# A change to a kernel

A Trainium2 kernel in raw Bass. Each change is traced through the code before it is run; then its result is given, and at the end why.

## The inputs

From the reference program:

~~~python
D_MODEL = 1024
BATCH = 1
SEQ = 256
DEPTH = 1
D_MIX = D_MODEL
D_LRU = D_MIX // 2
D_ATTN = D_MIX - D_LRU
N_LRU_BLOCKS = 8
LRU_BLOCK = D_LRU // N_LRU_BLOCKS
CONV_WIDTH = 4
LRU_C = 8.0
N_HEADS = 8
HEAD_DIM = D_ATTN // N_HEADS
MOBA_BLOCK = 256
MOBA_TOPK = 3
Q_CHUNK = 32
REL_BUCKETS = 32
REL_MAX_DIST = 128
N_GROUPS = 4
EXPERTS_PER_GROUP = 8
N_EXPERTS = N_GROUPS * EXPERTS_PER_GROUP
EXPERT_TOPK = 2
D_EXPERT = 256
MOE_ROWS = 128
LN_EPS = 1e-5
DEEPNORM_ALPHA = (2.0 * DEPTH) ** 0.25
DEEPNORM_BETA = (8.0 * DEPTH) ** -0.25
N_MOD = 6
D_IN_PROJ = 2 * D_LRU + 3 * D_ATTN
DEPTH_2 = 4
N_MIXERS = 3
N_SUB = 3
NORM_EPS = 1e-6
D_FF = 2816
MACARON_W = 0.5
N_A = (DEPTH_2 + 2) // 3
N_B = (DEPTH_2 + 1) // 3
N_C = DEPTH_2 // 3
N_A_VRES = max(N_A - 1, 0)
RW_HEAD = 64
RW_HEADS = D_MODEL // RW_HEAD
RW_DECAY_LORA = max(32, int(round(1.8 * D_MODEL ** 0.5 / 32)) * 32)
RW_AAA_LORA = max(32, int(round(1.8 * D_MODEL ** 0.5 / 32)) * 32)
RW_GN_EPS = 64e-5
MB_GROUPS = 8
def setup_inputs(seed=0):
    out = dict(first_inputs(seed))
    for name, value in second_inputs(seed + 1).items():
        if name != "x":
            out[name + "_2"] = value
    return out
def setup_inputs(seed=0):
    import zlib
    import numpy as np
    out = dict(_drawn_inputs(seed))
    spreads = {}
    factors = {'b_ada': 3.141,
     'conv_b': 7.651,
     'w_gate_a': 2.778,
     'b_gate_a': 8.0,
     'b_gate_x': 8.0,
     'norm_lru_g': 8.0,
     'norm_attn_g': 8.0,
     'b_router_group': 8.0,
     'b_router_expert': 26.595,
     'rw_w1_2': 8.0,
     'rw_w2_2': 8.0,
     'rw_a0_2': 6.151,
     'rw_k_k_2': 3.685,
     'rw_k_a_2': 3.339,
     'rw_ln_w_2': 5.434,
     'rw_ln_b_2': 8.0,
     'rw_v0_2': 64.0,
     'rw_v1_2': 21.52,
     'mb_conv_b_2': 7.457,
     'mb_D_2': 3.614,
     'mb_norm_g_2': 4.056,
     'sw_q_norm_2': 8.0,
     'sw_k_norm_2': 8.0,
     'sw_sinks_2': 64.0,
     'rw_v2_2': 8.0}
    for name, (base, spread) in spreads.items():
        noise = np.random.default_rng([zlib.crc32(name.encode()), seed]).standard_normal(out[name].shape)
        drawn = base * np.exp(spread * noise) if base else spread * noise
        out[name] = jnp.asarray(drawn.astype(out[name].dtype))
    for name, factor in factors.items():
        out[name] = (out[name] * factor).astype(out[name].dtype)
    return out
~~~

## The kernel

This version passes the check below. Parts that the changes do not touch are left out, as marked.

~~~python
from contextlib import ExitStack
import numpy as np
import concourse.bass as bass
from concourse import mybir
P = 128
SEQ = 256
D = 1024
KC = D // P
D_LRU, D_ATTN = 512, 512
HEADS_A, HEAD = 8, 64
REL_BUCKETS, REL_MAX_DIST = 32, 128
N_GROUPS, PER_GROUP = 4, 8
# ... lines 13 to 18 left out
LN_EPS, NORM_EPS, GN_EPS = 1e-5, 1e-6, 64e-5
ALPHA = 2.0 ** 0.25
RW_HEADS = D // HEAD
MB_INNER, MB_GROUPS, MB_STATE, MB_HEADS = 2 * D, 8, 128, 32
# ... lines 23 to 25 left out
SLOTS, UNIT = 4, 6144
LEVELS = 6
HALF = P // 2
# ... lines 29 to 48 left out
    both = np.concatenate([w1, w3], axis=1)
# ... lines 50 to 96 left out
    place, fill, last = {}, [], {}
# ... lines 98 to 111 left out
    rows, at = [], 0
    for u in range(len(fill)):
        rows.append(None if u in repeated else at)
# ... lines 115 to 179 left out
    place, at = {}, 0
# ... lines 181 to 188 left out
        at, n = place[name]
# ... lines 190 to 214 left out
    at, n = place["router_b"]
# ... lines 216 to 222 left out
    place, at = {}, 0
# ... lines 224 to 231 left out
        at, n = place[name]
# ... lines 233 to 237 left out
    row, col = i[:, None] % HALF, np.arange(HALF)[None, :]
# ... lines 239 to 268 left out
        self.sem = nc.semaphore(name).__enter__()
        self.before = 0
        self.made = 0
    def count(self, n):
        self.made += n
        return n
    def at(self, k):
        return self.before + k
# ... lines 277 to 280 left out
        self.rows, _ = stream_rows(place, fill)
# ... lines 282 to 284 left out
        at = nc.sbuf_base
# ... lines 286 to 288 left out
        at = nc.sbuf_base
# ... lines 290 to 295 left out
        at = nc.sbuf_base
# ... lines 297 to 305 left out
        self.by_token = sb("by_token", [P, 8])
# ... lines 307 to 311 left out
        self.psum = nc.alloc_psum_tensor("banks", [P, 8, 512], F32)
# ... lines 313 to 323 left out
    def const(self, name):
        at, n = const_plan()[0][name]
        return self.consts[:, at:at + n]
    def load_const(self, sync, name, dst):
        at, n = const_plan()[0][name]
# ... lines 329 to 331 left out
    def col(self, name):
        at, n = column_plan()[0][name]
        return self.cols[:, at:at + n]
    def event(self, name):
        if name not in self.names:
            self.names[name] = Event(self.nc, name)
        return self.names[name]
# ... lines 339 to 342 left out
    def load_ahead(self, sync, upto_key, upto=0, after=None):
# ... lines 344 to 360 left out
        unit, at, n, _ = self.place[key]
        pe.wait_ge(self.loaded[unit % SLOTS].sem, 16 * (unit // SLOTS + 1))
        return self.ring[:, unit % SLOTS, at:at + n]
    def used(self, pe, key, instruction, done=None):
# ... lines 365 to 383 left out
    unit, at, n, _ = core.place[key]
# ... lines 385 to 392 left out
    unit, at, n, _ = core.place[key]
# ... lines 394 to 396 left out
def weight_parts(core, b, key, slots, kcs=KC):
    unit, at, n, _ = core.place[key]
# ... lines 399 to 404 left out
def project_split(core, pe, b, key, slots, x, out, done, kcs=KC):
# ... lines 406 to 410 left out
        last = three_products(pe, out, [part[:, k, :] for part in w], [part[:, k, :] for part in x], k == 0, k == kcs - 1)
    core.used(pe, key, last, done)
def project_first_pair(core, pe, keys, slots, x, bank, arrived, done, kcs=KC, per=1):
# ... lines 414 to 440 left out
        def _(sync):
            s = core.event("stored")
            sync.dma_start(out.rearrange("(c p) t -> p c t", p=P), core.x[:]).then_inc(s.sem, s.count(16))
            sync.wait_ge(s.sem, s.at(16))
# ... lines 445 to 456 left out
        self.core, self.c_row = core, core.bufs[:, 3, D:2 * D]
# ... lines 458 to 469 left out
        at = 4 * LATER_HALVES[i // 4] + i % 4
# ... lines 471 to 477 left out
        core, part = self.core, slice(at, at + KC)
# ... lines 479 to 483 left out
    rows = [core.bufs[:, 1 + q, :] for q in range(2)]
    buckets = core.bufs[:, 0, 0:2 * SEQ]
    bank = lambda h: core.psum[:, 4 + h % 4, :]
    with core.nc.Block() as block:
        x_loaded, consts_loaded, cols_loaded = (core.event(n) for n in ("x_loaded", "consts_loaded", "cols_loaded"))
        summed, centered, squared, square_sums, root_spread = (core.event(n) for n in (
            "x_summed", "centered", "squared", "square_sum", "spread"))
# ... lines 491 to 524 left out
        def _(pool):
            pair_sums(core, pool, squares, squared, core.event("x_paired"), per=2)
# ... lines 527 to 569 left out
def pair_sums(core, pool, squares, squared, paired, per=1, offset=0, pairs=KC // 2):
# ... lines 571 to 574 left out
def token_sums(core, pe, rows, bank, arrived, summed, n=KC, per=1, first=0):
# ... lines 576 to 596 left out
        last = pe.matmul(core.psum[:, bank, 0:SEQ], core.const("ones"), rows[:, c, :], start=(c == 0), stop=(c == KC - 1))
    last.then_inc(summed.sem, summed.count(1))
def spread_tokens(core, pe, column, bank, spread, at=0):
    for t in range(2):
        last = pe.matmul(core.psum[:, bank, at + t * P:at + (t + 1) * P],
                         core.by_token[:, column + t:column + t + 1].to_broadcast([P, P]), core.const("ident"),
                         start=True, stop=True)
# ... lines 604 to 606 left out
        at = t * heads + 2 * c
        last = pe.matmul(core.psum[:, bank, at:at + 2], rows[:, c, t * P:(t + 1) * P], core.const("heads")[:, 0:P:HEAD], start=True, stop=True)
# ... lines 609 to 616 left out
def root_of_tokens(core, act, turn=0, n=2):
    scaled, rooted = core.event("scaled"), core.event("rooted")
    act.wait_ge(scaled.sem, scaled.at(turn + 1))
    act.activation(core.by_token[:, 2:2 + n], core.by_token[:, 2:2 + n], ACT.Sqrt).then_inc(rooted.sem, rooted.count(1))
def inverse_root_of_tokens(core, dve, bank, count, eps, turn=0, n=2):
    scaled, rooted, inverse = core.event("scaled"), core.event("rooted"), core.event("inverse")
# ... lines 623 to 627 left out
    def __init__(self, core, kind, squares, bank, eps=NORM_EPS, turn=0):
        self.core, self.kind, self.squares, self.bank, self.eps, self.turn = core, kind, squares, bank, eps, turn
        self.ready, self.squared, self.summed, self.spread = (core.event(n) for n in ("x_ready", "x_squared", "x_summed", "x_spread"))
# ... lines 631 to 635 left out
        core = self.core
# ... lines 637 to 671 left out
def center_stage(core, cent, squares, gain, shift, dst, mean_bank, pre=None, then=None, next_bank=6, before=None, beside=None):
    with core.nc.Block() as block:
        centered, squared, summed, spread, shifted = (
            core.event(n) for n in ("centered", "squared", "square_sum", "spread", "x_ready"))
        after = NextNorm(core, then, squares, next_bank, turn=1) if then else None
        center_paired = core.event("center_paired")
        @block.tensor
        def _(pe):
            inverse = core.event("inverse")
            token_sums(core, pe, squares[:, 0:KC:2, :], 4, center_paired, summed, n=KC // 2)
            pe.wait_ge(inverse.sem, inverse.at(1))
            spread_tokens(core, pe, 2, ROOT_BANK, spread)
            if after:
                after.on_tensor(pe)
        @block.scalar
        def _(act):
            center_on_scalar(core, act, cent, squares, centered, squared)
            root_of_tokens(core, act)
            for c in range(KC):
                apply_shift(core, act, dst, cent, shift, c, shifted)
                if c and then == "root":
                    after.square(act, c - 1)
            if then == "root":
                after.square(act, KC - 1)
                root_of_tokens(core, act, turn=1)
        @block.gpsimd
        def _(pool):
            if beside:
                beside(pool)
            pair_sums(core, pool, squares, squared, center_paired, per=2)
            if after:
                after.on_gpsimd(pool)
# ... lines 704 to 722 left out
        squared, summed, spread = (core.event(x) for x in ("squared", "square_sum", "spread"))
        @block.gpsimd
        def _(pool):
            later.load(pool, LATER_SUMS["output"][0:4])
        @block.tensor
        def _(pe):
            inverse = core.event("inverse")
            token_sums(core, pe, squares, 4, squared, summed, n=n)
            token_sums(core, pe, squares, 6, squared, summed, n=n, first=n)
            pe.wait_ge(inverse.sem, inverse.at(1))
            for q in range(2):
                spread_tokens(core, pe, 2 + 2 * q, ROOT_BANK, spread, at=q * SEQ)
        @block.scalar
        def _(act):
            for c in range(KC):
                act.activation(squares[:, c, :], rows[:, c, :], ACT.Square).then_inc(squared.sem, squared.count(1))
            root_of_tokens(core, act, n=4)
        @block.vector
        def _(dve):
            for number in LATER_SUMS["pair_norm"]:
                later.sum(dve, number)
            dve.wait_ge(summed.sem, summed.at(2))
            inverse_root_of_tokens(core, dve, 4, float(n * P), LN_EPS, n=4)
            dve.wait_ge(spread.sem, spread.at(2))
            for c in range(KC):
                dve.scalar_tensor_tensor(rows[:, c, :], rows[:, c, :], gains[c // n][:, c % n:c % n + 1],
                                         core.psum[:, ROOT_BANK, (c // n) * SEQ:(c // n + 1) * SEQ], ALU.mult, ALU.mult)
    core.end_stage()
def glu_stage(core, key, n, src, residual, ada, shift=None, early=0, pre=None, then=None, next_key=None, ahead=None):
# ... lines 752 to 759 left out
    after = NextNorm(core, then, core.buf(6), 0) if then else None
# ... lines 761 to 800 left out
        def _(sync):
            if halves:
                sync.dma_start(c_row, core.c_rows[1:2, :].to_broadcast([P, D])).then_inc(c_loaded.sem, c_loaded.count(16))
            core.load_ahead(sync, (key, n - 1))
# ... lines 805 to 965 left out
            def _(pool):
                after.on_gpsimd(pool)
# ... lines 968 to 1095 left out
    core.split_early = len(ahead[0]) if ahead else 0
# ... lines 1097 to 1112 left out
        projected, raw_copied, u_high, u_low, convolved, summed = (
            core.event(s) for s in ("projected", "raw_copied", "u_high", "u_low", "convolved", "first_sums"))
# ... lines 1115 to 1122 left out
        def _(pool):
            pool.wait_ge(rows_stored.sem, rows_stored.made)
            later.load(pool, LATER_SUMS["recurrence"])
        @block.sync
        def _(sync):
            core.load_ahead(sync, None, SLOTS - 1)
            sync.wait_ge(u_low.sem, u_low.at(KC))
            core.load_ahead(sync, ("gate_x", 0))
# ... lines 1131 to 1208 left out
def lru_stage(core, xc, y_act, out, r, i, a, th, u, bias, later):
    lam, s = core.col("lam"), core.small
    neg, pos, e, t, z, sp, c8, nc8 = (s[:, 4 * k:4 * k + 4] for k in range(8))
    with core.nc.Block() as block:
        gate_sums, sigmoids, small_exp, small_in, rates, decays, roots, root_in = (
            core.event(n) for n in ("gate_sums", "sigmoids", "small_exp", "small_in", "rates", "decays", "roots", "root_in"))
        bank = lambda g: core.psum[:, 2 * g:2 * g + 2, :].rearrange("p b (c t) -> p (b c) t", t=SEQ)
        read = core.event("rows_read")
        @block.sync
        def _(sync):
            for t in range(2):
                for h in range(HEADS_A):
                    src = bass.AP(core.scratch.tensor, h * 2 * SEQ + (SEQ - 1) - t * P, [[HEADS_A * 2 * SEQ - 1, P], [1, SEQ]])
                    sync.dma_start(bias[:, h, t, :], src).then_inc(read.sem, read.count(16))
            sync.wait_ge(read.sem, read.at(16 * 16))
        @block.tensor
        def _(pe):
            for g, key in enumerate(("gate_a", "gate_x")):
                w = core.weights(pe, (key, 0)).rearrange("p (c m) -> p c m", c=4)
                for c in range(4):
                    last = pe.matmul(bank(g)[:, c, :], w[:, c, :], xc[:, c, :], start=True, stop=True)
                core.used(pe, (key, 0), last, gate_sums)
# ... lines 1231 to 1269 left out
def attention_stage(core, heads, q, k, v, bias, out, s_buf, p_buf, pt_buf, sinks=None, beside=None):
    scale = HEAD ** -0.5
    ident = core.const("ident")
    stat = lambda h, n: core.small[:, 64 + 16 * (h % 2) + 2 * n:64 + 16 * (h % 2) + 2 * n + 2]
    bank = lambda n, h: core.psum[:, 2 * n + h % 2, :].rearrange("p (a t) -> p a t", a=2)
    with core.nc.Block() as block:
        scored, maxed, exped, normed, turned, turned_sb, attended, stored = (
# ... lines 1277 to 1279 left out
            def _(pool):
                beside(pool)
        @block.tensor
        def _(pe):
# ... lines 1284 to 1289 left out
            def turn(h):
# ... lines 1291 to 1373 left out
    after = NextNorm(core, "mean", None, 6)
# ... lines 1375 to 1380 left out
        def _(pool):
            later.load(pool, LATER_SUMS["output"][4:11])
            later.load(pool, LATER_SUMS["center"])
        @block.sync
        def _(sync):
            core.load_ahead(sync, ("w_out", KC - 1))
        @block.tensor
        def _(pe):
            project_first_pair(core, pe, keys[0:2], w_slots, (high, low), core.psum[:, 0, :], u_low, projected, per=2)
            for b in range(2, KC):
                project_split(core, pe, b, keys[b], w_slots, (high, low), y[:, b, :], projected)
            after.on_tensor(pe)
        @block.scalar
        def _(act):
            for c in range(0, KC, 2):
                act.activation(high[:, c:c + 2, :], merged[:, c:c + 2, :], ACT.Copy).then_inc(u_high.sem, u_high.count(1))
                if c in (0, 2):
                    weight_high(core, act, c // 2, keys[c // 2], w_slots, projected)
            for b in range(2, KC):
                weight_high(core, act, b, keys[b], w_slots, projected)
# ... lines 1401 to 1422 left out
def output_stage(core, key, n, rows, high, low, slots, residual, pre, next_key=None):
    y = core.psum[:, 0:4, :].rearrange("p b (c t) -> p (b c) t", t=SEQ)
    after = NextNorm(core, "root", core.buf(9), 4)
# ... lines 1426 to 1434 left out
        def _(sync):
            core.load_ahead(sync, keys[-1])
        @block.tensor
        def _(pe):
            project_first_pair(core, pe, keys[0:2], slots, (high, low), core.psum[:, 0, :], u_low, projected, kcs=n, per=2)
            for b in range(2, KC):
                project_split(core, pe, b, keys[b], slots, (high, low), y[:, b, :], projected, kcs=n)
            after.on_tensor(pe)
# ... lines 1443 to 1456 left out
        def _(pool):
            after.on_gpsimd(pool)
# ... lines 1459 to 1479 left out
def moe_stage(core, u, residual, gate):
# ... lines 1481 to 1487 left out
    at = 2 * n
# ... lines 1489 to 1517 left out
    turned = lambda j: core.psum[:, 2 + (j + 1) % 2, 0:SEQ]
# ... lines 1519 to 1521 left out
    after = NextNorm(core, "mean", None, 0)
# ... lines 1523 to 1539 left out
    with nc.Block() as block:
# ... lines 1541 to 1551 left out
        def _(sync):
            core.load_ahead(sync, ("router", 0))
            sync.dma_start(gate_c_row, core.c_rows[0:1, :].to_broadcast([P, D])).then_inc(c_loaded.sem, c_loaded.count(16))
            sync.dma_start(c_row, core.c_rows[1:2, :].to_broadcast([P, D])).then_inc(c_loaded.sem, c_loaded.count(16))
            core.load_ahead(sync, None, unit0 + N_EXPERTS)
            sync.wait_ge(index_ready.sem, index_ready.at(1))
            core.group_base = sync.value_load(core.group_index[0:1, 0:1], min_val=0, max_val=G - 1) * E + core.rows[unit0]
            core.load_ahead(sync, ("moe", units - 1))
        @block.tensor
        def _(pe):
            ident, ones = core.const("ident"), core.const("ones")
# ... lines 1563 to 1568 left out
            def weight(number, j, b, columns):
# ... lines 1570 to 1782 left out
        def _(pool):
            for i in range(2 * WINDOWS - 2):
                pool.wait_ge(y_scaled.sem, y_scaled.at(i + 1))
                rows = core.x[:, 4 * (i % 2):4 * (i % 2) + 4, :].rearrange("p c t -> p (c t)")
                pool.tensor_tensor(rows, rows, scaled_y, ALU.add).then_inc(x_added.sem, x_added.count(1))
# ... lines 1788 to 1905 left out
def first_block(core, x_in):
# ... lines 1907 to 1916 left out
    bias = core.buf(8, 2).rearrange("p (h a) t -> p h a t", h=HEADS_A)
    lru_stage(core, xc, y_act, lru_out, core.spare[:].rearrange("p (c t) -> p c t", t=SEQ), core.buf(6)[:, 0:4, :], core.buf(6)[:, 4:8, :],
              core.buf(4)[:, 0:4, :], core.buf(4)[:, 4:8, :], bias, later)
    rows = lambda x, h: x[HEAD * (h % 2):HEAD * (h % 2) + HEAD, h // 2, :]
# ... lines 1921 to 1944 left out
    center_stage(core, core.buf(1), core.buf(2), core.gain, sh2, u, 7, before=shift_sums)
    moe_stage(core, u, residual(g2), g2)
    center_stage(core, core.buf(0), core.buf(1), core.col("ln2_g"), core.col("ln2_b"), core.x, 0, first_gain, "root")
def window_projection_stage(core, rows, shift, qk, v_tok, squares, gains):
# ... lines 1949 to 1951 left out
    with core.nc.Block() as block:
        projected, u_high, u_low, v_high, v_low = (core.event(s) for s in ("projected", "u_high", "u_low", "v_high", "v_low"))
        squared, summed, scaled, rooted, inverse, spread = (
            core.event(s) for s in ("squared", "square_sum", "scaled", "rooted", "inverse", "spread"))
        heads = 24
        values = core.small[:, 256:256 + 2 * heads]
        def spread_bank(c):
            return core.psum[:, (1, 2, 3, 4, 5, 0)[c // 2], (c % 2) * SEQ:(c % 2 + 1) * SEQ]
# ... lines 1960 to 1965 left out
        def _(sync):
            core.load_ahead(sync, ("sw_v", 0))
            core.load_const(sync, "band", core.bufs[:, 7, D:D + 2 * SEQ])
# ... lines 1969 to 2052 left out
    rows = lambda x, c, h: x[HEAD * (h % 2):HEAD * (h % 2) + HEAD, c, :]
# ... lines 2054 to 2082 left out
        def _(sync):
            core.load_ahead(sync, keys[-1])
        @block.gpsimd
        def _(pool):
            for c in range(KC):
                pool.wait_ge(shifted.sem, shifted.at(c + 1))
                pool.tensor_tensor(dx[:, c, 1:], h[:, c, :SEQ - 1], h[:, c, 1:], ALU.subtract)
                pool.tensor_scalar(dx[:, c, 0:1], h[:, c, 0:1], -1.0, None, ALU.mult)\
                    .then_inc(dx_ready.sem, dx_ready.count(1))
# ... lines 2092 to 2225 left out
        at = RW_HEADS - 2 - 2 * c
        last = pe.matmul(out, slide[:, at:at + RW_HEADS], x[:, c, :], start=(c == 0), stop=(c == KC - 1))
# ... lines 2228 to 2231 left out
        last = pe.matmul(out[base:base + HEAD, c * SEQ:(c + 1) * SEQ],
                         core.const("ident")[0:RW_HEADS, h:h + 1].to_broadcast([RW_HEADS, HEAD]), by_head, start=True, stop=True)
    return last
def rwkv_scale_stage(core, n, h, dx, x_w, x_g, x_a, r, k, v, lw, a, g):
    s = core.small
    mid, end, e_mid, e_end, e_first, less_mid, plus_mid = (s[:, 16 * q:16 * q + 16] for q in range(7))
    values = s[:, 256:256 + 2 * RW_HEADS]
# ... lines 2239 to 2244 left out
    rate = -float(np.exp(-0.5))
    with core.nc.Block() as block:
# ... lines 2247 to 2249 left out
        sig = {x: core.event(x) for x in names}
# ... lines 2251 to 2256 left out
        w_bank, a_bank, g_bank, spread_bank = (lambda q: bank(q % 3)), (lambda q: bank(3 + q % 3)), (lambda q: bank(4 + q % 2)), bank
        @block.sync
        def _(sync):
            core.load_ahead(sync, None, core.place[(f"g2{n}", 1)][0] + SLOTS - 1)
            if n == 0:
                sync.wait_ge(sig["v_first_stored"].sem, sig["v_first_stored"].made)
        @block.gpsimd
        def _(pool):
            pool.memset(narrow[32:HEAD, 1, :], 0.0)
            made(pool.memset(narrow[HEAD:P, 1, :], 0.0), "padded")
# ... lines 2267 to 2384 left out
        def _(act):
# ... lines 2386 to 2405 left out
            wait(act, "scaled", 1)
# ... lines 2407 to 2427 left out
def rwkv_chunk_stage(core, r, k, v, a, b, squares, wides, tails, rest, centering):
# ... lines 2429 to 2441 left out
    scaled = core.state[:, 1, :].rearrange("p (c m) -> p c m", m=HEAD)
# ... lines 2443 to 2446 left out
    ident = core.const("ident")
# ... lines 2448 to 2461 left out
    with core.nc.Block() as block:
# ... lines 2463 to 2472 left out
        def _(pe):
# ... lines 2474 to 2495 left out
            def turn_k_and_b(n, g):
                if n:
                    wait(pe, "y_sb", through(n - 1, g))
                    wait(pe, "state_sb", through(n - 1, g))
# ... lines 2500 to 2512 left out
            def products_with_k(n, g, part):
                if part == 0:
                    wait(pe, "turned_sb", through(n, g))
# ... lines 2516 to 2663 left out
        def _(act):
            def copy(out, src, waited, count, signal):
# ... lines 2666 to 2692 left out
            def y_copies(n):
                for g in both:
                    here = lambda x: x[:, 4 * g:4 * g + 4, n * P:(n + 1) * P]
                    y = banks(g)[:, 0, :].rearrange("p (c t) -> p c t", c=4)
                    wait(act, "y_sums", through(n, g))
# ... lines 2698 to 2719 left out
        def _(pool):
            for n in range(2):
                for level in range(1, LEVELS):
                    for g in both:
                        if level == 1:
                            wait(pool, "ab_sb", through(n, g))
                        if n or level > 1:
                            wait(pool, "level_x", level_through(n, g, level) - 2)
                        done(pool.tensor_tensor(masked[g], ab_[g], above[:, level, :].unsqueeze(1).to_broadcast([P, 8, HALF]), ALU.mult),
                             "level_mask")
        @block.vector
        def _(dve):
            link = chain(core, dve, "dve")
            all8 = lambda m: m.unsqueeze(1).to_broadcast([P, 8, HALF])
            spread = lambda m: m.unsqueeze(1).unsqueeze(1).to_broadcast([m.shape[0], 4, 2, HALF])
# ... lines 2735 to 2783 left out
            def states():
                for g in both:
                    wait(dve, "state_sums", g + 1)
# ... lines 2787 to 2791 left out
                for g in both:
                    wait(dve, "state_sb", g + 1)
# ... lines 2794 to 2826 left out
def rwkv_norm_stage(core, n, y, cent, squares, bonus, g, out, loads):
    values = core.small[:, 256:256 + 2 * RW_HEADS]
    pair = lambda x, q: x[:, 2 * q:2 * q + 2, :]
    with core.nc.Block() as block:
        summed, scaled, rooted, inverse, spread, bonus_ready, normed, added = (
# ... lines 2832 to 2835 left out
        def _(sync):
            core.load_ahead(sync, None, loads)
        @block.tensor
        def _(pe):
            for c in range(KC):
                last = sums_by_token(core, pe, squares, c, 5, RW_HEADS)
            last.then_inc(summed.sem, summed.count(1))
            pe.wait_ge(inverse.sem, inverse.at(1))
            for c in range(KC):
                spread_by_token(core, pe, root_bank(c), values, c, RW_HEADS).then_inc(spread.sem, spread.count(1))
        @block.scalar
        def _(act):
            def with_bias(q):
                for c in (2 * q, 2 * q + 1):
                    last = act.activation(bonus[:, c, :], bonus[:, c, :], ACT.Identity, bias=core.col(f"ln_b{n}")[:, c:c + 1])
                last.then_inc(bonus_ready.sem, bonus_ready.count(1))
            with_bias(0)
            act.wait_ge(scaled.sem, scaled.at(1))
            act.activation(values, values, ACT.Sqrt).then_inc(rooted.sem, rooted.count(1))
            for q in range(1, KC // 2):
                with_bias(q)
        @block.vector
        def _(dve):
            dve.wait_ge(summed.sem, summed.at(1))
            dve.tensor_scalar(values, core.psum[:, 5, 0:2 * RW_HEADS], 1.0 / HEAD, GN_EPS, ALU.mult, ALU.add).then_inc(scaled.sem, scaled.count(1))
            dve.wait_ge(rooted.sem, rooted.at(1))
            dve.reciprocal(values, values).then_inc(inverse.sem, inverse.count(1))
# ... lines 2863 to 2868 left out
            for c in range(KC):
                if c % 2 == 0:
                    dve.wait_ge(spread.sem, spread.at(c + 2))
# ... lines 2872 to 2891 left out
def mamba_projection_stage(core, rows, shift, z, xbc, raw, dt_raw):
# ... lines 2893 to 2897 left out
    with core.nc.Block() as block:
# ... lines 2899 to 2903 left out
        def _(sync):
            core.load_ahead(sync, ("mb_in", 2 * pairs))
# ... lines 2906 to 2922 left out
        def _(act):
# ... lines 2924 to 2926 left out
            def first_taps(q):
                act.wait_ge(evacuated.sem, evacuated.at(z_pairs + q + 1))
                for c in (2 * q, 2 * q + 1):
                    e = act.activation(xbc[:, c, :], raws[q % 3][:, c % 2, 0:SEQ], ACT.Identity,
                                       bias=core.col("mb_conv_b")[:, c:c + 1], scale=core.col("mb_conv_w")[:, c:c + 1])
# ... lines 2932 to 2959 left out
        def _(dve):
# ... lines 2961 to 2971 left out
            w = core.col("mb_conv_w")
# ... lines 2973 to 2988 left out
                    else:
                        taps(q, 2)
                        taps(q, 3)
            dve.wait_ge(projected.sem, projected.at(2 * pairs + 1))
            dve.tensor_copy(dt_raw, core.psum[0:MB_HEADS, 7, 0:SEQ])
    core.end_stage()
def mamba_prepare_stage(core, x, b, x_tok, b_tok, work, dt_raw, acum, by_token):
    H = MB_HEADS
    rows = lambda q: work[0:H, q * SEQ:(q + 1) * SEQ]
    e, t, s, dt, decay, pos = (rows(q) for q in range(6))
# ... lines 2999 to 3006 stand in the diff
            for n, (src, dst, ck, q) in enumerate(groups):
                if n >= 7:
                    pe.wait_ge(turned_sb.sem, turned_sb.at(n - 6))
                for c in range(4):
# ... lines 3011 to 3017 stand in the diff
        def _(act):
            act.wait_ge(exp_in.sem, exp_in.at(1))
            act.activation(a_neg, core.col("mb_A_log")[0:H, :], ACT.Exp)
# ... lines 3021 to 3027 stand in the diff
                    .then_inc(turned_sb.sem, turned_sb.count(1))
        @block.vector
        def _(dve):
            link = chain(core, dve, "dve")
            link(dve.tensor_scalar(dt_raw, dt_raw, core.col("mb_dt_bias")[0:H, :], None, ALU.add))
            link(dve.tensor_scalar(pos, dt_raw, 0.0, None, ALU.max))
            dve.scalar_tensor_tensor(e, dt_raw, -1.0, dt_raw, ALU.mult, ALU.min).then_inc(exp_in.sem, exp_in.count(1))
            dve.wait_ge(exped.sem, exped.at(1))
            log1p_series(dve, link, dt, e, t, s)
            link(dve.tensor_tensor(dt, dt, pos, ALU.add))
            link(dve.tensor_scalar(t, dt, a_neg, -1.0, ALU.mult, ALU.mult))
            for ck in range(2):
# ... lines 3040 to 3058 stand in the diff
    with core.nc.Block() as block:
# ... lines 3060 to 3067 stand in the diff
        def _(pe):
            def pairs_and_rows(g):
                if g:
                    pe.wait_ge(sig["cb_sb"].sem, sig["cb_sb"].at(g))
                for a in range(2):
                    now = slice(a * P, (a + 1) * P)
                    last = pe.matmul(core.psum[:, 0, now], b[:, g, now], c_[:, g, now], start=True, stop=True)
                last.then_inc(sig["cb_sums"].sem, sig["cb_sums"].count(1))
                if g >= 2:
                    pe.wait_ge(sig["diffs"].sem, sig["diffs"].at(g - 1))
                    pe.wait_ge(sig["rows_exp"].sem, sig["rows_exp"].at(g - 1))
                for h in range(4):
                    last = pe.matmul(rows[g % 2][:, h, :, :], core.const("ident")[0:H, 4 * g + h:4 * g + h + 1].to_broadcast([H, P]), acum,
                                     start=True, stop=True)
                last.then_inc(sig["row_sums"].sem, sig["row_sums"].count(1))
            def square_sums(g):
                pe.wait_ge(squared.sem, squared.at(g + 1))
                for t in range(2):
                    for c in (2 * g, 2 * g + 1):
                        last = pe.matmul(core.psum[:, 5, t * MB_GROUPS + g:t * MB_GROUPS + g + 1], z[:, c, t * P:(t + 1) * P],
                                         core.const("ones")[:, 0:1], start=(c == 2 * g), stop=(c == 2 * g + 1))
                return last
            def state_sums(g):
                pe.wait_ge(sig["xw_sb"].sem, sig["xw_sb"].at(g + 1))
                if g:
# ... lines 3093 to 3098 stand in the diff
            for g in range(MB_GROUPS):
                if g + 1 < MB_GROUPS:
                    state_sums(g + 1)
                pe.wait_ge(sig["m_sb"].sem, sig["m_sb"].at(g + 1))
                pe.wait_ge(sig["cs_sb"].sem, sig["cs_sb"].at(g + 1))
                pe.wait_ge(sig["state_sb"].sem, sig["state_sb"].at(g + 1))
                if g:
                    pe.wait_ge(sig["y_sb"].sem, sig["y_sb"].at(g))
                for h in range(4):
# ... lines 3108 to 3113 stand in the diff
                            last = pe.matmul(out, state[:, h * HEAD:(h + 1) * HEAD], cs[g % 2][:, h, :], start=False, stop=True)
                last.then_inc(sig["y_sums"].sem, sig["y_sums"].count(1))
# ... lines 3116 to 3143 stand in the diff
                    act.wait_ge(sig["y_sums"].sem, sig["y_sums"].at(g))
                act.activation(state, core.psum[:, 3, 0:4 * HEAD], ACT.Copy)\
                    .then_inc(sig["state_sb"].sem, sig["state_sb"].count(1))
            decays(0)
            row_exps(0)
            state_copy(0)
            for g in range(MB_GROUPS):
# ... lines 3151 to 3207 stand in the diff
                    last = dve.scalar_tensor_tensor(x[:, 2 * g + c, :], x[:, 2 * g + c, :], core.col("mb_D")[:, 2 * g + c:2 * g + c + 1],
                                                    y[:, c, :], ALU.mult, ALU.add)
                last.then_inc(sig["y_sb"].sem, sig["y_sb"].count(1))
                dve.wait_ge(sig["y_sb"].sem, sig["y_sb"].at(g + 1))
                dve.tensor_tensor(x[:, 2 * g:2 * g + 2, :], x[:, 2 * g:2 * g + 2, :], z[:, 2 * g:2 * g + 2, :], ALU.mult)\
# ... lines 3213 to 3227 stand in the diff
    xbc = core.buf(3, 4)
    b, c_ = core.buf(5), core.buf(6)
    x_tok = core.bufs[:, 7:9, :]
    b_tok = core.bufs[:, 0:1, 0:1024]
    dt_raw, acum = core.state[0:MB_HEADS, 0, 0:SEQ], core.state[0:MB_HEADS, 0, SEQ:2 * SEQ]
    by_token, state = core.state[:, 1, 0:5 * MB_HEADS], core.state[:, 1, 5 * MB_HEADS:5 * MB_HEADS + 4 * HEAD]
    mamba_projection_stage(core, u, core.mod[:, 3 * KC:4 * KC], z, xbc, core.bufs[:, 9, :], dt_raw)
    mamba_prepare_stage(core, x, b, x_tok, b_tok, core.bufs[:, 9, :], dt_raw, acum, by_token)
    mamba_scan_stage(core, x, z, b, c_, x_tok, b_tok, acum, by_token, core.bufs[:, 9, :], core.bufs[:, 0, 1024:2048],
                     core.spare[:, 0:512], state)
    output_stage(core, "mb_out", MB_INNER // P, x, core.split_buf(0, 2), core.split_buf(3, 2),
                 [core.bufs_split[:, q, :] for q in (5, 6, 7)], gated_residual(core), last_gain(core, i))
EARLY_RANGES = 4
def adaln_gain(core, dve, link, i, sub):
    scale = core.mod[:, (3 * sub + 1) * KC:(3 * sub + 2) * KC]
    g = core.col(f"norm_g{i}")[:, sub * KC:(sub + 1) * KC]
    if sub < 2:
        made = (slice(0, EARLY_RANGES * KC), slice(EARLY_RANGES * KC, 9 * KC - 4))[sub]
        link(dve.tensor_tensor(core.mod[:, made], core.mod_sums[:, made], core.col(f"ada_b{i}")[:, made], ALU.add))
    link(dve.scalar_tensor_tensor(core.gain[:], scale, 1.0, g, ALU.add, ALU.mult))
def last_gain(core, i):
    return lambda dve, link: adaln_gain(core, dve, link, i, 2)
def layer_ffn(core, i, s, early, next_key=None, ahead=None):
# ... lines 3251 to 3254 left out
    def pre(dve, link):
        if s:
            late = slice(9 * KC - 4, 9 * KC)
            link(dve.tensor_tensor(core.mod[:, late], core.mod_sums[:, late], core.col(f"ada_b{i}")[:, late], ALU.add))
# ... lines 3259 to 3272 left out
def build(nc, place, fill, parts, stream, ada, c_rows, cols, consts, rel_bias, x_in, out):
# ... lines 3274 to 3276 left out
    core.scratch = nc.dram_tensor("bias_rows", (P, HEADS_A, 2 * SEQ), F32, kind="Internal").ap()
# ... lines 3278 to 3311 left out
~~~

## The check

Each version is built for the chip and then run in the instruction-level simulator with its race detector on. The run must end, and the outputs must be finite and agree with the reference within bounds. A version can fail by a data race, a semaphore race, a deadlock, NaN or inf, wrong values, a read of memory that it has not written, or a refusal by the build. The simulator fills memory that was never written with NaN and refuses most reads of bytes that still belong to an earlier tile.

## Change 1, to the kernel above

~~~diff
--- before.py
+++ after.py
@@ -2999,8 +2999,8 @@
     a_neg = core.small[0:H, 0:1]
     ident = core.const("ident")
     with core.nc.Block() as block:
-        exp_in, exped, rate, acum_ready, decay_ready, dt_tokens, turned, turned_sb, dt_weight = (core.event(q) for q in (
-            "exp_in", "exped", "rate", "acum_ready", "decay_ready", "dt_tokens", "turned", "turned_sb", "dt_weight"))
+        exp_in, exped, rate, acum_ready, dt_tokens, turned, turned_sb, dt_weight = (core.event(q) for q in (
+            "exp_in", "exped", "rate", "acum_ready", "dt_tokens", "turned", "turned_sb", "dt_weight"))
         groups = [(x, x_tok, ck, q) for ck in range(2) for q in range(4)] + [(b, b_tok, 0, q) for q in range(2)]
         @block.tensor
         def _(pe):
@@ -3011,7 +3011,7 @@
                     last = pe.transpose(core.psum[:, n % 7, c * P:(c + 1) * P], src[:, 4 * q + c, ck * P:(ck + 1) * P], ident)
                 last.then_inc(turned.sem, turned.count(1))
             pe.wait_ge(dt_weight.sem, dt_weight.at(1))
-            for n, (src, ck) in enumerate(((dt, 0), (dt, 1), (acum, 0), (acum, 1), (pos, 0))):
+            for n, (src, ck) in enumerate(((dt, 0), (dt, 1), (acum, 0), (acum, 1), (decay, 0))):
                 last = pe.transpose(core.psum[:, 7, n * H:(n + 1) * H], src[:, ck * P:(ck + 1) * P], ident[0:H, 0:H])
             last.then_inc(dt_tokens.sem, dt_tokens.count(1))
         @block.scalar
@@ -3021,7 +3021,7 @@
             act.activation(e, e, ACT.Exp).then_inc(exped.sem, exped.count(1))
             act.wait_ge(acum_ready.sem, acum_ready.at(1))
             act.activation(decay[:, 0:P], acum[:, 0:P], ACT.Exp, bias=acum[:, P - 1:P], scale=-1.0)\
-                .then_inc(decay_ready.sem, decay_ready.count(1))
+                .then_inc(dt_weight.sem, dt_weight.count(1))
             for n, (src, dst, ck, q) in enumerate(groups):
                 act.wait_ge(turned.sem, turned.at(n + 1))
                 act.activation(dst[:, ck, 4 * q * P:4 * (q + 1) * P], core.psum[:, n % 7, :], ACT.Copy)\
@@ -3040,19 +3040,19 @@
                 last = dve.tensor_tensor_scan(acum[:, ck * P:(ck + 1) * P], core.const("ones")[0:H, :], t[:, ck * P:(ck + 1) * P],
                                               0.0, ALU.mult, ALU.add)
             last.then_inc(acum_ready.sem, acum_ready.count(1))
-            dve.wait_ge(decay_ready.sem, decay_ready.at(1))
-            dve.tensor_tensor(pos[:, 0:P], dt[:, 0:P], decay[:, 0:P], ALU.mult).then_inc(dt_weight.sem, dt_weight.count(1))
             dve.wait_ge(dt_tokens.sem, dt_tokens.at(1))
             dve.tensor_copy(by_token, core.psum[:, 7, 0:5 * H])
     core.end_stage()
 def mamba_scan_stage(core, x, z, b, c_, x_tok, b_tok, acum, by_token, part, decay, row_part, state):
     H = MB_HEADS
     dt, ac = (by_token[:, q * 2 * H:(q + 1) * 2 * H].rearrange("p (a h) -> p a h", a=2) for q in range(2))
-    weight = by_token[:, 4 * H:5 * H]
-    m = part[:, 0:1024].rearrange("p (h a t) -> p h a t", h=4, a=2)
-    d = decay.rearrange("p (h a t) -> p h a t", h=4, a=2)
+    to_end = by_token[:, 4 * H:5 * H]
+    d = [q.rearrange("p (h a t) -> p h a t", h=4, a=2) for q in (decay, part[:, 0:1024])]
+    heads_of = lambda q, g: q[:, 4 * g:4 * g + 4].unsqueeze(2).to_broadcast([P, 4, HEAD])
+    x_of = lambda a, g: x_tok[:, a, 4 * g * HEAD:4 * (g + 1) * HEAD].rearrange("p (h m) -> p h m", h=4)
+    TURN = MB_GROUPS // 2
     cs = [q.rearrange("p (h t) -> p h t", h=4) for q in (part[:, 1024:1536], row_part)]
-    cb = part[:, 1536:1792].rearrange("p (a t) -> p a t", a=2)
+    cb = part[:, 1536:1792]
     xw = part[:, 1792:2048]
     upto = core.const("causal")[:, P:2 * P]
     values = core.small[:, 256:256 + 2 * MB_GROUPS]
@@ -3060,8 +3060,10 @@
         gated, squared, summed, scaled, rooted, inverse, spread = (
             core.event(s) for s in ("evacuated", "squared", "square_sum", "scaled", "rooted", "inverse", "spread"))
         def spread_bank(g):
-            return core.psum[:, (6, 7, 1, 2)[g // 2], (g % 2) * SEQ:(g % 2 + 1) * SEQ]
-        names = ("cb_sums", "cb_sb", "row_sums", "diffs", "decays", "rows_exp", "cs_sb", "xw_sb", "state_sums", "state_sb", "m_sb", "y_sums", "y_sb")
+            return core.psum[:, (1, 2, 6, 7)[g // 2], (g % 2) * SEQ:(g % 2 + 1) * SEQ]
+        def turn_values(turn):
+            return values.rearrange("p (t g) -> p t g", t=2)[:, :, turn * TURN:(turn + 1) * TURN]
+        names = ("cb_sums", "cb_sb", "row_sums", "diffs", "decays", "rows_exp", "cs_sb", "x_weighed", "xw_sb", "state_sums", "state_sb", "m_sb", "y_sums", "y_sb")
         sig = {q: core.event(q) for q in names}
         rows = [core.psum[:, at:at + 2, :].rearrange("p b (h a t) -> p (b h) a t", h=2, a=2) for at in (1, 6)]
         @block.tensor
@@ -3093,6 +3095,14 @@
                     pe.wait_ge(sig["state_sb"].sem, sig["state_sb"].at(g))
                 pe.matmul(core.psum[:, 3, 0:4 * HEAD], b_tok[:, 0, g * P:(g + 1) * P], xw, start=True, stop=True)\
                     .then_inc(sig["state_sums"].sem, sig["state_sums"].count(1))
+            def spread_turn(turn):
+                pe.wait_ge(inverse.sem, inverse.at(turn + 1))
+                for g in range(turn * TURN, (turn + 1) * TURN):
+                    for t in range(2):
+                        at = t * MB_GROUPS + g
+                        last = pe.matmul(spread_bank(g)[:, t * P:(t + 1) * P], values[:, at:at + 1].to_broadcast([P, P]),
+                                         core.const("ident"), start=True, stop=True)
+                    last.then_inc(spread.sem, spread.count(1))
             pairs_and_rows(0)
             state_sums(0)
             pairs_and_rows(1)
@@ -3108,6 +3118,7 @@
                     base = HEAD * (h % 2)
                     xh = lambda a: x_tok[:, a, (4 * g + h) * HEAD:(4 * g + h + 1) * HEAD]
                     for a in range(2):
+                        m = d[g % 2]
                         out = core.psum[base:base + HEAD, 4, (h // 2) * SEQ + a * P:(h // 2) * SEQ + (a + 1) * P]
                         last = pe.matmul(out, xh(a), m[:, h, a, :], start=True, stop=(a == 0))
                         if a:
@@ -3116,28 +3127,36 @@
                 if g + 2 < MB_GROUPS:
                     pairs_and_rows(g + 2)
                 if g:
-                    square_sums(g - 1)
+                    last = square_sums(g - 1)
+                    if g == TURN:
+                        last.then_inc(summed.sem, summed.count(1))
+                if g == MB_GROUPS - 2:
+                    pe.wait_ge(sig["diffs"].sem, sig["diffs"].at(MB_GROUPS - 1))
+                    pe.wait_ge(sig["rows_exp"].sem, sig["rows_exp"].at(MB_GROUPS - 1))
+                    spread_turn(0)
             square_sums(MB_GROUPS - 1).then_inc(summed.sem, summed.count(1))
-            pe.wait_ge(inverse.sem, inverse.at(1))
-            for g in range(MB_GROUPS):
-                for t in range(2):
-                    at = t * MB_GROUPS + g
-                    last = pe.matmul(spread_bank(g)[:, t * P:(t + 1) * P], values[:, at:at + 1].to_broadcast([P, P]), core.const("ident"),
-                                     start=True, stop=True)
-                last.then_inc(spread.sem, spread.count(1))
+            spread_turn(1)
         @block.scalar
         def _(act):
             def square(g):
                 act.wait_ge(gated.sem, gated.at(g + 1))
                 act.activation(z[:, 2 * g:2 * g + 2, :], x[:, 2 * g:2 * g + 2, :], ACT.Square).then_inc(squared.sem, squared.count(1))
             def row_exps(g):
-                act.wait_ge(sig["diffs"].sem, sig["diffs"].at(g + 1))
+                act.activation(cs[g % 2], rows[g % 2][:, :, 1, :], ACT.Exp).then_inc(sig["rows_exp"].sem, sig["rows_exp"].count(1))
+            def decays(g):
+                act.wait_ge(sig["row_sums"].sem, sig["row_sums"].at(g + 1))
                 if g >= 2:
                     act.wait_ge(sig["y_sums"].sem, sig["y_sums"].at(g - 1))
-                act.activation(cs[g % 2], rows[g % 2][:, :, 1, :], ACT.Exp).then_inc(sig["rows_exp"].sem, sig["rows_exp"].count(1))
-            def decays(g):
+                for h in range(4):
+                    for a in range(2):
+                        last = act.activation(d[g % 2][:, h, a, :], rows[g % 2][:, h, a, :], ACT.Relu, scale=-1.0,
+                                              bias=ac[:, a, 4 * g + h:4 * g + h + 1])
+                last.then_inc(sig["diffs"].sem, sig["diffs"].count(1))
                 act.wait_ge(sig["diffs"].sem, sig["diffs"].at(g + 1))
-                act.activation(d, d, ACT.Exp).then_inc(sig["decays"].sem, sig["decays"].count(1))
+                act.activation(d[g % 2], d[g % 2], ACT.Exp, scale=-1.0).then_inc(sig["decays"].sem, sig["decays"].count(1))
+            def root(turn):
+                act.wait_ge(scaled.sem, scaled.at(turn + 1))
+                act.activation(turn_values(turn), turn_values(turn), ACT.Sqrt).then_inc(rooted.sem, rooted.count(1))
             def state_copy(g):
                 act.wait_ge(sig["state_sums"].sem, sig["state_sums"].at(g + 1))
                 if g:
@@ -3151,57 +3170,68 @@
                 if g + 1 < MB_GROUPS:
                     decays(g + 1)
                     row_exps(g + 1)
+                    if g == MB_GROUPS - 2:
+                        root(0)
                     state_copy(g + 1)
                 square(g)
-            act.wait_ge(scaled.sem, scaled.at(1))
-            act.activation(values, values, ACT.Sqrt).then_inc(rooted.sem, rooted.count(1))
+            root(1)
+        @block.gpsimd
+        def _(pool):
+            for g in range(MB_GROUPS):
+                for a in range(2):
+                    last = pool.tensor_tensor(x_of(a, g), x_of(a, g), heads_of(dt[:, a, :], g), ALU.mult)
+                last.then_inc(sig["x_weighed"].sem, sig["x_weighed"].count(1))
         @block.vector
         def _(dve):
             link = chain(core, dve, "dve")
             def weigh(g):
+                dve.wait_ge(sig["x_weighed"].sem, sig["x_weighed"].at(g + 1))
                 if g:
                     dve.wait_ge(sig["state_sums"].sem, sig["state_sums"].at(g))
-                for h in range(4):
-                    head = 4 * g + h
-                    last = dve.tensor_scalar(xw[:, h * HEAD:(h + 1) * HEAD], x_tok[:, 0, head * HEAD:(head + 1) * HEAD],
-                                             weight[:, head:head + 1], None, ALU.mult)
-                last.then_inc(sig["xw_sb"].sem, sig["xw_sb"].count(1))
-            def diffs(g):
-                dve.wait_ge(sig["row_sums"].sem, sig["row_sums"].at(g + 1))
+                dve.tensor_tensor(xw.rearrange("p (h m) -> p h m", h=4), x_of(0, g), heads_of(to_end, g), ALU.mult)\
+                    .then_inc(sig["xw_sb"].sem, sig["xw_sb"].count(1))
+            def pairs_kept(g):
+                dve.wait_ge(sig["cb_sums"].sem, sig["cb_sums"].at(g + 1))
                 if g:
                     dve.wait_ge(sig["m_sb"].sem, sig["m_sb"].at(g))
-                for h in range(4):
-                    for a in range(2):
-                        last = dve.tensor_scalar(d[:, h, a, :], rows[g % 2][:, h, a, :], ac[:, a, 4 * g + h:4 * g + h + 1], 0.0,
-                                                 ALU.subtract, ALU.min)
-                last.then_inc(sig["diffs"].sem, sig["diffs"].count(1))
-            def pairs_kept(g):
-                dve.wait_ge(sig["cb_sums"].sem, sig["cb_sums"].at(g + 1))
-                dve.tensor_tensor(cb, core.psum[:, 0, 0:SEQ].rearrange("p (a t) -> p a t", a=2),
-                                                  upto.unsqueeze(1).to_broadcast([P, 2, P]), ALU.mult)\
+                dve.tensor_tensor(cb.rearrange("p (a t) -> p a t", a=2), core.psum[:, 0, 0:SEQ].rearrange("p (a t) -> p a t", a=2),
+                                  upto.unsqueeze(1).to_broadcast([P, 2, P]), ALU.mult)\
                     .then_inc(sig["cb_sb"].sem, sig["cb_sb"].count(1))
             def row_parts(g):
                 dve.wait_ge(sig["rows_exp"].sem, sig["rows_exp"].at(g + 1))
                 dve.tensor_tensor(cs[g % 2], cs[g % 2], c_[:, g, P:SEQ].unsqueeze(1).to_broadcast([P, 4, P]), ALU.mult)\
                     .then_inc(sig["cs_sb"].sem, sig["cs_sb"].count(1))
+            def norm_values(turn):
+                dve.wait_ge(summed.sem, summed.at(turn + 1))
+                dve.tensor_scalar(turn_values(turn), core.psum[:, 5, 0:2 * MB_GROUPS].rearrange("p (t g) -> p t g", t=2)
+                                  [:, :, turn * TURN:(turn + 1) * TURN], 1.0 / (2 * P), NORM_EPS, ALU.mult, ALU.add)\
+                    .then_inc(scaled.sem, scaled.count(1))
+            def norm_inverse(turn):
+                dve.wait_ge(rooted.sem, rooted.at(turn + 1))
+                dve.reciprocal(turn_values(turn), turn_values(turn)).then_inc(inverse.sem, inverse.count(1))
+            def norm_apply(turn):
+                for c in range(2 * turn * TURN, 2 * (turn + 1) * TURN):
+                    if c % 4 == 0:
+                        dve.wait_ge(spread.sem, spread.at(c // 2 + 2))
+                    dve.scalar_tensor_tensor(x[:, c, :], x[:, c, :], core.col("mb_norm_g")[:, c:c + 1], spread_bank(c // 2),
+                                             ALU.mult, ALU.mult)
             weigh(0)
-            diffs(0)
             pairs_kept(0)
             weigh(1)
             row_parts(0)
             for g in range(MB_GROUPS):
                 dve.wait_ge(sig["decays"].sem, sig["decays"].at(g + 1))
                 dve.wait_ge(sig["cb_sb"].sem, sig["cb_sb"].at(g + 1))
-                for h in range(4):
-                    for a in range(2):
-                        last = dve.scalar_tensor_tensor(m[:, h, a, :], d[:, h, a, :], dt[:, a, 4 * g + h:4 * g + h + 1], cb[:, a, :],
-                                                        ALU.mult, ALU.mult)
-                last.then_inc(sig["m_sb"].sem, sig["m_sb"].count(1))
+                m = d[g % 2].rearrange("p h a t -> p h (a t)")
+                dve.tensor_tensor(m, m, cb.unsqueeze(1).to_broadcast([P, 4, SEQ]), ALU.mult).then_inc(sig["m_sb"].sem, sig["m_sb"].count(1))
                 if g + 1 < MB_GROUPS:
-                    diffs(g + 1)
                     pairs_kept(g + 1)
                 if g + 2 < MB_GROUPS:
                     weigh(g + 2)
+                if g == MB_GROUPS - 2:
+                    norm_values(0)
+                if g == MB_GROUPS - 1:
+                    norm_apply(0)
                 dve.wait_ge(sig["y_sums"].sem, sig["y_sums"].at(g + 1))
                 y = core.psum[:, 4, :].rearrange("p (c t) -> p c t", c=2)
                 for c in range(2):
@@ -3213,15 +3243,11 @@
                     .then_inc(gated.sem, gated.count(1))
                 if g + 1 < MB_GROUPS:
                     row_parts(g + 1)
-            dve.wait_ge(summed.sem, summed.at(1))
-            dve.tensor_scalar(values, core.psum[:, 5, 0:2 * MB_GROUPS], 1.0 / (2 * P), NORM_EPS, ALU.mult, ALU.add)\
-                .then_inc(scaled.sem, scaled.count(1))
-            dve.wait_ge(rooted.sem, rooted.at(1))
-            dve.reciprocal(values, values).then_inc(inverse.sem, inverse.count(1))
-            for c in range(2 * MB_GROUPS):
-                if c % 4 == 0:
-                    dve.wait_ge(spread.sem, spread.at(c // 2 + 2))
-                dve.scalar_tensor_tensor(x[:, c, :], x[:, c, :], core.col("mb_norm_g")[:, c:c + 1], spread_bank(c // 2), ALU.mult, ALU.mult)
+                if g == MB_GROUPS - 2:
+                    norm_inverse(0)
+            norm_values(1)
+            norm_inverse(1)
+            norm_apply(1)
     core.end_stage()
 def mamba(core, i):
     u, z, x = core.buf(0), core.buf(1, 2), core.buf(3, 2)
~~~

### Trace

1. The hunks in order.
- Prepare, names: `decay_ready` goes.
- Prepare, tensor: the fifth transpose into bank 7 takes `decay`, not `pos`.
- Prepare, scalar: the decay Exp increments `dt_weight`. The vector wait and product on `pos` go.
- Scan, views: `d` becomes two buffers, `decay` and `part[:, 0:1024]`. `m` overwrites `d` in place, and `cb` is flat at 1536:1792.
- Scan, norm: `spread_bank` order is (1,2,6,7), and `turn_values` takes 4 groups. `x_weighed` is new.
- Tensor: `spread_turn` is added. `summed` rises at g=4 and at the end.
- Scalar: the differences move here as Relu then Exp, and `root(turn)` is added.
- Pool: scales `x_tok` by `dt` in place.
- Vector: `diffs` goes. `norm_values`, `norm_inverse` and `norm_apply` run in two turns, the first inside g=6 and g=7.

2. Prepare. Does PE transpose ready data? The Exp waits `acum_ready.at(1)`, incremented by the second scan after the linked work on `dt`. PE then waits `dt_weight.at(1)`, so `dt`, `acum` and `decay[:, 0:P]` are written. Only `decay[:, 0:P]` is read for the fifth, and that is what the Exp wrote. Bank 7 is outside `n % 7`, and the copy of 5*H columns waits `dt_tokens`.

3. Values. Old d was min(row-ac, 0), then Exp. New is Relu(-row+ac), then Exp with scale -1, which gives exp(min(row-ac, 0)). Old m carried dt by source token. Now `x_tok[:, a]` carries dt[:, a] on the same partitions, so the product is equal. The old state weight was dt(0)*decay(0), and x*dt*`to_end` equals it. Shapes: x_of and heads_of are [P,4,64]; m and broadcast cb are [P,4,256]. Pool touches SBUF only.

4. Pool order. Could PE read unscaled x? `weigh(g)` waits `x_weighed.at(g+1)`, put on the a=1 instruction. PE's `state_sums(g)` waits `xw_sb.at(g+1)` before y(g) reads `xh(0)` and `xh(1)`. Each core works on its own partitions in turn, so a=0 is finished too.

5. Double buffers. At group 2, `decays(2)` waits `y_sums.at(1)`, i.e. y(0), the last reader of d[0] and cs[0]; `row_exps(2)` follows it. At group 7 it waits `y_sums.at(6)`, i.e. y(5). The in-place multiply waits `decays.at(g+1)`. `pairs_kept(g)` waits `m_sb.at(g)` before rewriting cb. The Relu writes are closed by the `diffs.at(g+1)` wait ahead of the Exp.

6. Row banks. `pairs_and_rows(g)` waits `diffs.at(g-1)` and `rows_exp.at(g-1)`, covering both ACT readers of group g-2. `spread_turn(0)` writes banks 1 and 2, last read for group 6, and its caller waits for 7 of both signals. `spread_turn(1)` writes banks 6 and 7 after y(7), which waited `m_sb.at(8)` and `cs_sb.at(8)`, both downstream of group 7's ACT reads.

7. Deadlock at g=6? PE waits `inverse.at(1)` after emitting the seventh `y_sums` and `square_sums(5)`. DVE reaches `norm_inverse(0)` after `y_sums.at(7)`, `rows_exp.at(8)` and `rooted.at(1)`. ACT's `root(0)` needs `row_sums` 8, from PE trip 5, and `scaled` 1. DVE's `norm_values(0)` needs `summed` 1, from PE trip 4. `square_sums(5)` needs `gated` 6, from DVE trip 5. The chain moves. In trip 7 `norm_apply(0)` waits `spread` 2 and 4, already posted by PE in trip 6. The second turn waits 6 and 8 of eight.

8. Bank 5. The old code read it once, after the final `square_sums`. Now `norm_values(0)` reads columns 0-3 and 8-11 after `summed.at(1)`, which PE posts in trip 4 after `square_sums(3)`. PE still writes bank 5: `square_sums(4)` in trip 5, (5) in trip 6, (6) in trip 7, (7) at the end, at columns g and 8+g. Columns are disjoint, but the bank and all four quadrants are shared.

9. Is anything ordering those writes with the read? For (4): before the read, DVE's newest PE signal is `cb_sums.at(8)` in `pairs_kept(7)`. PE posts that at the start of `pairs_and_rows(7)` in trip 5, before `square_sums(4)`. PE waits there on `squared.at(5)`, which comes from gating group 4, before the read. Neither direction is ordered.

10. For (5): PE trip 6 waits `xw_sb` 8, `state_sb` 7, `m_sb` 7, `cs_sb` 7, `y_sb` 6 and `squared` 6. On DVE `m_sb` 7 is posted in trip 6 before `norm_values(0)`; the other DVE signals come from trip 5. ACT's `state_copy(6)` and `square(5)` precede `root(0)`. So once `m_sb` 7 is posted PE may run y(6) and `square_sums(5)` while DVE is still at the read. The wait on `inverse.at(1)` comes only after `square_sums(5)`. For (6): `square(6)` follows `root(0)`, which waits `scaled.at(1)`, so that one is ordered.

11. Do disjoint columns excuse it? The Trainium skill's PSUM page says a TensorE write and a VectorE read on the same bank and quadrant at once collide even at disjoint columns, and it asks for guarding by bank. The previous code obeyed this: `row_exps` waited `diffs` although both engines only read the rows. `norm_apply` also still waits for both halves of a spread bank.

12. Remaining norm work. `start=True` in later groups clears bits, not data, so finished columns keep their sums. The in-place `norm_apply(0)` on x chunks 0-7 follows the squares of groups 0-3 through `summed`. The two turns of `values` use disjoint columns.

13. Arithmetic, buffers and waiting chains hold. The one fault is bank 5: `norm_values(0)` on VectorE is unordered with `square_sums(4)` and `square_sums(5)` on TensorE. An order-based detector that works by bank should report it; one that compares only bytes would let it through, and this leaves some doubt. The forecast is a data race of the PSUM bank kind.

Verdict before the run: it fails with a data race (chance of passing: 30 in 100).

### Result

The version failed with a data race.

~~~text
PsumBankConflict: PSUM bank conflict (core 0): DVE READ(banks) and the earlier PE WRITE(banks) both use PSUM bank 5, partitions 0-31, and nothing orders them: the earlier instruction is PE instruction #10053 and engine DVE is only synchronized with PE instructions through #10045.
Prior Instruction I-17732 :  PE Matmult out=[dt.float32@banks_set+2572:[[4096, 128], [1, 1]]] in=[dt.float32@consts_sb_set+128:[[1374, 128], [1, 1]], dt.float32@bufs_set+4480:[[20480, 128], [1, 128]]] start_tensor_calc=False stop_tensor_calc=True tile_size=(128, 128) tile_position=(0, 0) 
Current Instruction I-18082 : DVE TensorScalarPtr wait:S[square_sum]>=17 out=[dt.float32@small_set+256:[[704, 128], [8, 2], [1, 4]]] in=[dt.float32@banks_set+2560:[[4096, 128], [8, 2], [1, 4]], 0.00390625, 0.000001] op0=AluOpType.mult reverse0=False op1=AluOpType.add reverse1=False apply_transpose=False is_tensor_scalar_addr=False is_scalar_tensor_tensor=False is_tensor_tensor_scan=False negate_second_output=False  update:S[scaled]++1
~~~

## Trying a fix

Step 9 found it. DVE's read at 2560 with `square_sum` at 17 is `norm_values(0)`; PE #10053 at 2572 is bank 5, column 12, so t=1 of `square_sums(4)`. PE must await `scaled` before that group; `square_sums(5)` of step 10 then follows too.

~~~diff
--- before.py
+++ after.py
@@ -3128,4 +3128,6 @@
                     pairs_and_rows(g + 2)
                 if g:
+                    if g == TURN + 1:
+                        pe.wait_ge(scaled.sem, scaled.at(1))
                     last = square_sums(g - 1)
                     if g == TURN:
~~~

`scaled` rises when the bank 5 read ends, so both unordered writes now follow it. The new risk is a deadlock in PE trip 5. Before `norm_values(0)`, DVE needs `x_weighed` 8, `state_sums` 7, `y_sums` 6, `rows_exp` 7, `decays` 7, `cb_sums` 8 and `summed` 1. None needs `square_sums(4)`; PE's own posts come earlier. The second `scaled` increment follows `summed` 2, behind this wait. A further fault hidden by the first remains possible. Chance of passing: 88 in 100.

The patched version passed the check.

The pass confirms that the wait closes the reported conflict and that PE trip 5 does not deadlock on it. The patched version was not run on a chip. The patch cures the fault and keeps the change whole. It gives up some overlap: `square_sums(4)`, and `state_sums(7)`, y(6) and `square_sums(5)` behind it, now wait for `norm_values(0)` in DVE trip 6. The pair with `square_sums(5)` was never reported; the code supports it.

## Why change 1 failed

The deciding rule, from the Trainium skill's PSUM page, is that accesses of two engines to one bank and quadrant need ordering even at disjoint columns. The old kernel read bank 5 once, after the final `square_sums`, and PE wrote that bank no more in the stage. By that page a chip is harmed when the accesses overlap: an error status and mostly wrong read data (not run).

The trace in hindsight. The forecast before the run was right. Steps 8 and 9 decided it, and both hold.

The result settles step 13's doubt: the checker works by bank, since the written column lies outside the columns that are read. The pass also agrees with steps 2 to 7, as far as the simulator shows.

To carry over. When a reduction held in one PSUM bank is read in parts while TensorE still fills other columns, check that each TensorE write to that bank in the quadrants read is ordered with the read, before it or after it; disjoint columns do not excuse it.
